# A change to a kernel

A Trainium2 kernel in raw Bass. Each change is traced through the code before it is run; then its result is given, and at the end why.

## The inputs

From the reference program:

~~~python
D_MODEL = 1024
BATCH = 1
SEQ = 1024
DEPTH = 1
DEC_BATCH = 8
DEC_SEQ = 8
PAST_LEN = 1024
PAGE_SIZE = 128
HEAD_DIM = 64
RWKV_HEADS = 4
RWKV_W = RWKV_HEADS * HEAD_DIM
W_LORA = 32
A_LORA = 32
G_LORA = 64
RWKV_PROJ = 3 * RWKV_W + W_LORA + A_LORA + G_LORA
GN_EPS = 64e-5
GMLP_GROUPS = 4
GMLP_W = GMLP_GROUPS * HEAD_DIM
CHUNK = 128
LN_EPS = 1e-5
SB_HEADS = 8
SB_W = SB_HEADS * HEAD_DIM
Q_BLOCK = 128
SB_BIAS_INIT = -6.0
D_MIX = RWKV_W + GMLP_W + SB_W
P_TOTAL = RWKV_PROJ + 2 * GMLP_W + 3 * SB_W
N_GROUPS = 4
EXPERTS_PER_GROUP = 4
N_EXPERTS = N_GROUPS * EXPERTS_PER_GROUP
TOP_K = 2
D_EXPERT = 256
N_MOD = 6
RMS_EPS = 1e-6
kernel_name = "hymba_rwkv7_gmlp_stickbreak_hmoe_step"
~~~

The reference program's inputs, by name, type and shape:

~~~text
x_prompt: float32 [1, 1024, 1024]
x_sample: float32 [8, 8, 1024]
cache_k: float32 [1, 80, 128, 8, 64]
cache_v: float32 [1, 80, 128, 8, 64]
page_table: int32 [8, 8]
state_rwkv: float32 [1, 8, 4, 64, 64]
state_rwkv_shift: float32 [1, 8, 896]
c_prompt: float32 [1, 1024]
c_sample: float32 [8, 1024]
norm1_g: float32 [1, 1024]
norm2_g: float32 [1, 1024]
w_mod: float32 [1, 1024, 6144]
b_mod: float32 [1, 6144]
w_in: float32 [1, 1024, 2944]
rwkv_mu: float32 [1, 896]
rwkv_w0: float32 [1, 256]
rwkv_w_up: float32 [1, 32, 256]
rwkv_a0: float32 [1, 256]
rwkv_a_up: float32 [1, 32, 256]
rwkv_g_up: float32 [1, 64, 256]
rwkv_k_k: float32 [1, 256]
rwkv_k_a: float32 [1, 256]
rwkv_r_k: float32 [1, 4, 64]
rwkv_ln_g: float32 [1, 256]
rwkv_ln_b: float32 [1, 256]
gmlp_ln_g: float32 [1, 256]
gmlp_ln_b: float32 [1, 256]
gmlp_ws: float32 [1, 4, 128, 128]
gmlp_bs: float32 [1, 4, 128]
sb_bias: float32 [1, 8]
w_out: float32 [1, 1024, 1024]
router_g_w: float32 [1, 1024, 4]
router_g_b: float32 [1, 4]
router_e_w: float32 [1, 1024, 16]
router_e_b: float32 [1, 16]
exp_wg: float32 [1, 16, 1024, 256]
exp_wu: float32 [1, 16, 1024, 256]
exp_wd: float32 [1, 16, 256, 1024]
final_g: float32 [1024]
~~~

## The kernel

This version passes the check below. Parts that the changes do not touch are left out, as marked.

~~~python
from contextlib import ExitStack
import numpy as np
import concourse.bass as bass
from concourse import mybir
F32 = mybir.dt.float32
I32 = mybir.dt.int32
U32 = mybir.dt.uint32
ALU = mybir.AluOpType
ACT = mybir.ActivationFunctionType
AXX = mybir.AxisListType.X
P = 128
D = 1024
KT = D // P
SEQ, SB, ST = 1024, 8, 8
NS = SB * ST
TOK = SEQ + NS
NT = SEQ // P
COLS = ((0, 512), (512, 1024), (1024, TOK))
HD = 64
# ... lines 20 to 22 left out
GW, GG = 256, 4
SBW, SH = 512, 8
OG = RPROJ
OQ = OG + 2 * GW
PAGE, NPAGE = 128, 8
# ... lines 28 to 33 stand in the diff
DECAY = float(np.exp(-0.5))
def each(eng, n, body, unroll=2):
    full = n // unroll
    if full > 1:
        with eng.Fori(0, full) as i:
# ... lines 39 to 45 left out
def ahead(eng, n, front, back, lead=1, back_first=False):
# ... lines 47 to 49 left out
    def both(t, u, r):
        if back_first:
            back(t, u, r)
        front(t + lead, (u + lead) % 2, r + (u + lead) // 2)
        if not back_first:
            back(t, u, r)
# ... lines 56 to 60 left out
def wait_apart(eng, sem, value, passed):
    eng.wait_ge(sem, value)
    eng.sem_inc(passed, 1)
class Phase:
    passed = []
# ... lines 66 to 70 left out
    def __exit__(self, *_):
        self.passed.extend(self.semaphores)
# ... lines 73 to 76 left out
    def clear_passed(self):
        if self.passed:
            self.nc.clear_and_free_semaphores(list(self.passed))
            self.passed.clear()
    def sb(self, name, shape, dt=F32):
        return self.ctx.enter_context(self.nc.sbuf_tensor(f"{self.name}_{name}", shape, dt))
    def ps(self, name, shape, dt=F32):
        return self.ctx.enter_context(self.nc.psum_tensor(f"{self.name}_{name}", shape, dt))
    def sem(self, name):
        self.semaphores.append(self.nc.alloc_semaphore(name=f"{self.name}_{name}"))
        return self.semaphores[-1]
def bc(ap, axis, n):
    return ap.unsqueeze(axis).to_broadcast([*ap.shape[:axis], n, *ap.shape[axis:]])
def constants(nc, ph, keep):
    ident, head_ones, neg_from, neg_ones = (keep[k] for k in ("ident", "head_ones", "neg_from", "neg_ones"))
    built = ph.sem("const_built")
    def build(pool):
        def fill(ap, value):
            nc.gpsimd.memset(ap, value).then_inc(built, 1)
        for at, half in enumerate((0, HD)):
            fill(head_ones[half:half + HD, half:half + HD], 1.0)
            pool.wait_ge(built, 2 * at + 1)
            fill(head_ones[half:half + HD, HD - half:P - half], 0.0)
            pool.wait_ge(built, 2 * at + 2)
# ... lines 101 to 104 left out
        pool.wait_ge(built, 8)
        nc.gpsimd.affine_select(out=ident[:, :], in_=ident[:, :], compare_op=ALU.not_equal, fill=1.0,
                                base=0, pattern=[[-1, P]], channel_multiplier=1).then_inc(built, 1)
        nc.gpsimd.affine_select(out=neg_from[:, :], in_=neg_from[:, :], compare_op=ALU.is_ge, fill=0.0,
                                base=0, pattern=[[-1, P]], channel_multiplier=1).then_inc(built, 1)
        pool.wait_ge(built, 10)
# ... lines 111 to 121 left out
def front(nc, T, keep):
    hT, v_sb, v_g, R, c_T, ident = (keep[x_] for x_ in ("hT", "v_sb", "v_g", "R", "c_T", "ident"))
    MR, RING, QUADS = SB + 1, 4, P // MOD_M
# ... lines 125 to 129 left out
    with Phase(nc, "fr") as ph:
# ... lines 131 to 137 left out
        rows = ph.sb("sums", [P, MOD_COLS])
# ... lines 139 to 142 left out
        build, built = constants(nc, ph, keep)
        names = ("c_loaded bias_loaded silu_done c_turned cT_zeroed cT_ready sq_done ms_done rt_done rstd_done scaled turned "
                 "h_kept mod_step rows_kept mod_turned mod_ready h_by_dve h_by_act s_scaled s_ready v_done vg_kept vs_kept")
        s = {x_: ph.sem(x_) for x_ in names.split()}
        x_loaded = [ph.sem(f"x_loaded{n}") for n in range(NT + 1)]
        w_loaded = [ph.sem(f"w_loaded{u}") for u in range(RING)]
        wv_loaded = ph.sem("wv_loaded")
# ... lines 150 to 153 left out
        with ph.block() as block:
# ... lines 155 to 178 left out
            def _(pool):
                build(pool)
                h_s = hT[:, :, SEQ:TOK].rearrange("p k (b t) -> p k b t", b=SB)
                pool.wait_ge(s["h_kept"], NT + 1)
                pool.wait_ge(s["mod_ready"], 2)
                for k in range(KT):
                    last = nc.gpsimd.tensor_tensor(h_s[:, k, :, :], h_s[:, k, :, :], bc(gain_T[:, k, 0:SB], 2, ST), ALU.mult)
                last.then_inc(s["s_scaled"], 1)
                pool.wait_ge(s["s_scaled"], 1)
                for k in range(KT):
                    last = nc.gpsimd.tensor_tensor(h_s[:, k, :, :], h_s[:, k, :, :], bc(shift_T[:, k, 0:SB], 2, ST), ALU.add)
                last.then_inc(s["s_ready"], 1)
# ... lines 191 to 219 left out
            def _(pe):
                pe.wait_ge(built, 10)
# ... lines 222 to 224 left out
                nc.tensor.transpose(ps_c[:, KT, 0:KT], g_rows[:, :], ident[0:KT, 0:KT]).then_inc(s["c_turned"], 1)
# ... lines 226 to 322 left out
def chunk_masks(nc, pool, keep, built):
    masks, own, I2, ident = (keep[x_] for x_ in ("masks", "own", "I2", "ident"))
    count = [0]
    def step(ins):
        count[0] += 1
        ins.then_inc(built, 1)
        pool.wait_ge(built, count[0])
    def select(ap, op, base, pattern, mult):
        step(nc.gpsimd.affine_select(out=ap, in_=ap, compare_op=op, fill=0.0, base=base, pattern=pattern,
                                     channel_multiplier=mult))
    for h in range(2):
        rows = slice(h * HD, h * HD + HD)
# ... lines 335 to 340 left out
        for ap, pattern in ((masks["s"][rows, :, :], [[0, 3], [-ST, SB], [0, ST]]), (own[rows, :], [[-ST, SB]])):
# ... lines 342 to 345 left out
def rwkv_project(nc, T, keep, mod_rows):
    hT, R, B, ends, gates = (keep[x_] for x_ in ("hT", "R", "B", "ends", "rwkv_g"))
    mT, c_T, head_ones, ident, last_rows = (keep[x_] for x_ in ("mT", "c_T", "head_ones", "ident", "last_rows"))
# ... lines 349 to 358 left out
    for at in ((6, 1), (6, 2)):
        mods_at.pop(at)
    for at in ((3, 2), (4, 2), (5, 2)):
# ... lines 362 to 369 left out
    with Phase(nc, "rp") as ph:
# ... lines 371 to 400 left out
        with ph.block() as block:
# ... lines 402 to 454 left out
            def _(pool):
                chunk_masks(nc, pool, keep, s["masks_built"])
# ... lines 457 to 632 left out
            def _(dve):
                V = nc.vector
                count = [0]
                def step(ins):
                    count[0] += 1
                    ins.then_inc(s["did"], 1)
                    dve.wait_ge(s["did"], count[0])
# ... lines 640 to 728 left out
def rwkv_chunks(nc, T, keep):
    gates = keep["rwkv_g"]
    R, B, mT, ends = keep["R"], keep["B"], keep["mT"], keep["ends"]
# ... lines 732 to 735 left out
    L_, N_ = 0, 1
# ... lines 737 to 742 left out
    with Phase(nc, "rc") as ph:
        RING = 3
# ... lines 745 to 752 left out
        S, S_sum = ph.sb("S", [P, 2, 2, C]), ph.sb("S_sum", [P, 2, C])
# ... lines 754 to 773 left out
        with ph.block() as block:
# ... lines 775 to 798 left out
            def _(pe):
# ... lines 800 to 857 left out
                def square(n, k):
                    L, N = pw[:, (k - 1) % RING, L_, :, :], pw[:, (k - 1) % RING, N_, :, :]
# ... lines 860 to 1101 left out
                    def step(i, ins):
                        ins.then_inc(g["normed"], 1)
                        dve.wait_ge(g["normed"], STEPS_OF_NORM * n + i)
# ... lines 1105 to 1223 left out
def gated_mlp(nc, T, keep):
    hT, mT, v_g, ident = keep["hT"], keep["mT"], keep["v_g"], keep["ident"]
    G = GG * NT
    parts = [(slice(0, P), slice(0, NT), G, 0), (slice(0, NS), slice(NT, NT + 1), GG, 1)]
    with Phase(nc, "gm") as ph:
# ... lines 1229 to 1242 left out
        def groups(t, part, size=None):
            rows, tiles, n, _ = part
            return t[rows, tiles, :].rearrange("p t (g c) -> p (t g) c", c=HD)
        with ph.block() as block:
# ... lines 1247 to 1266 left out
            def _(pool):
                nc.gpsimd.memset(ws_s[:, :, :], 0.0).then_inc(zeroed, 1)
                pool.wait_ge(loaded, 16 * (3 + 2 * GG + SB))
                nc.gpsimd.affine_select(out=ws[:, :, :], in_=ws[:, :, :], compare_op=ALU.is_ge, fill=0.0, base=0,
                                        pattern=[[0, GG], [-1, P]], channel_multiplier=1).then_inc(masked, 1)
                nc.gpsimd.affine_select(out=ws_s[:, :, :], in_=ws_s[:, :, :], compare_op=ALU.is_ge, fill=0.0, base=0,
                                        pattern=[[0, GG], [-1, NS]], channel_multiplier=1).then_inc(masked, 1)
# ... lines 1274 to 1304 left out
            def _(act):
                for rows, tiles, _, _ in parts:
                    nc.scalar.activation(v_g[rows, tiles, :], v_g[rows, tiles, :], ACT.Gelu_apprx_tanh).then_inc(gelus, 1)
                for i, (rows, _, n, _) in enumerate(parts):
                    act.wait_ge(did, LN_STEPS // 2 * i + 6)
                    nc.scalar.activation(st[2][rows, i, 0:n], st[1][rows, i, 0:n], ACT.Sqrt).then_inc(rooted, 1)
                for f, ps in enumerate((ps_u, ps_u1)):
                    act.wait_ge(u_done, f + 1)
                    nc.scalar.activation(mT[:, 2 + f, :], ps[:, 0:TOK], ACT.Gelu_apprx_tanh).then_inc(u_kept, 1)
                act.wait_ge(turned, 1)
                nc.scalar.activation(wsT[:, :, :].rearrange("p g t -> p (g t)"), ps_s[:, :], ACT.Copy).then_inc(turned_kept, 1)
                nc.scalar.activation(ws_sT[:, :, :].rearrange("p g t -> p (g t)"), ps_u[0:NS, 0:GG * NS],
                                     ACT.Copy).then_inc(turned_kept, 1)
            @block.vector
            def _(dve):
                count = [0]
                def step(ins):
                    count[0] += 1
                    ins.then_inc(did, 1)
                    dve.wait_ge(did, count[0])
                for i, part in enumerate(parts):
                    rows, tiles, n, _ = part
# ... lines 1327 to 1353 left out
def attention(nc, T, keep):
    hT, mT, v_sb, v_new, qs, ks = (keep[x_] for x_ in ("hT", "mT", "v_sb", "v_new", "qs", "ks"))
    ident = keep["ident"]
# ... lines 1357 to 1360 left out
    HALVES = [slice(0, HD), slice(HD, P)]
# ... lines 1362 to 1371 left out
    turned_at, count = {}, 0
# ... lines 1373 to 1381 left out
    with Phase(nc, "at") as ph:
# ... lines 1383 to 1399 left out
        with ph.block() as block:
# ... lines 1401 to 1428 left out
            def _(pool):
                nc.gpsimd.tensor_copy(v_new[:, :], v_sb[0:NS, NT, :])
                def mask(n, h):
                    at = slice(tile_of(n) * P, tile_of(n) * P + P)
                    pool.wait_ge(g["z_read"], 2 * first_chunk[n] + h + 1)
                    for t, fill in ((free[n % 2][:, h, at], 1.0), (A[:, n % 2, h, at], 0.0)):
                        last = nc.gpsimd.affine_select(out=t, in_=t, compare_op=ALU.is_gt, fill=fill, base=0, pattern=[[-1, P]],
                                                       channel_multiplier=1)
                    last.then_inc(g["masked"], 1)
                for n in range(UNITS):
                    for h in range(2):
                        mask(n, h)
# ... lines 1441 to 1620 left out
def sampled_attention(nc, T, keep):
    mT, v_new, qs, ks = keep["mT"], keep["v_new"], keep["qs"], keep["ks"]
    ident = keep["ident"]
# ... lines 1624 to 1629 left out
    with Phase(nc, "sa") as ph:
# ... lines 1631 to 1656 left out
        with ph.block() as block:
            @block.sync
            def _(sp):
                sp.wait_ge(g["bias_zeroed"], 1)
                for h in range(SH):
                    at = h // 2 * GROUP + h % 2 * ST
                    sp.dma_start(bias[at:at + ST, :], T["sb_bias"][:, h:h + 1].to_broadcast([ST, 1])).then_inc(g["bias_loaded"], 16)
                def load_keys(b, half):
                    sp.wait_ge(g["turned"], (b - 2) * NPAGE + (half + 1) * HALF)
                    load_half(sp, T["cache_k"], k[b % 2][:, half * HALF:(half + 1) * HALF, :], table, b, half, k_loaded[b % 2][half])
                for b in range(2, SB):
                    for half in range(2):
                        load_keys(b, half)
                for n in range(EARLY, EARLY + 2):
                    at = PROJECT_ORDER[n] * P
                    sp.dma_start(keep["rp_w"][:, n % 2, :, :], T["w_in"].rearrange("(k p) n -> p k n", p=P)[:, :, at:at + P]).then_inc(keep["rp_w_loaded"][n % 2], 16)
            @block.gpsimd
            def _(pool):
                def load_values(b, half):
                    i = 2 * b + half
                    if i >= V_SLOTS:
                        pool.wait_ge(g["values_done"], i - V_SLOTS + 1)
                    load_half(pool, T["cache_v"], v[i % V_SLOTS], table, b, half, v_loaded[i % V_SLOTS])
                nc.gpsimd.memset(bias[:, :], 0.0).then_inc(g["bias_zeroed"], 1)
                nc.gpsimd.iota(row_i[:, :], pattern=[[0, 1]], base=0, channel_multiplier=1).then_inc(g["counted"], 1)
                nc.gpsimd.iota(step_i[:, :], pattern=[[1, ST]], base=0, channel_multiplier=0).then_inc(g["counted"], 1)
                for b in range(SB):
                    for half in range(2):
                        load_values(b, half)
# ... lines 1686 to 1798 left out
            def _(dve):
                V = nc.vector
                count = [0]
                def step(ins):
                    count[0] += 1
                    ins.then_inc(g["ready"], 1)
                    dve.wait_ge(g["ready"], count[0])
# ... lines 1806 to 1858 left out
                def keep_output(b):
                    dve.wait_ge(g["y_turned"], b + 1)
                    for x_ in range(2):
                        rows, at = slice(x_ * HD, x_ * HD + HD), slice(x_ * ST, (x_ + 1) * ST)
                        V.tensor_tensor(mT[rows, KT - FT:KT, SEQ + b * ST:SEQ + (b + 1) * ST], ps_o[rows, :, at],
                                        y_new[rows, :, b, at], ALU.add).then_inc(g["y_kept"], 1)
# ... lines 1865 to 1879 left out
def out_project(nc, T, keep, mod_rows, h2_rows):
    mT, x1, logits, ident = keep["mT"], keep["x1"], keep["logits"], keep["ident"]
    NL = NGR + NE
    with Phase(nc, "op") as ph:
# ... lines 1884 to 1899 left out
        s = {x_: ph.sem(x_) for x_ in names.split()}
        stored = keep["h2_stored"]
        x_loaded = [ph.sem(f"x_loaded{x_}") for x_ in range(2)]
        with ph.block() as block:
            @block.sync
            def _(sp):
                x_tiles = T["x_prompt"].rearrange("(n p) d -> p n d", p=P)
                load_mod(sp, gate["p"], mod_rows, 2, s["gate_loaded"])
                sp.dma_start(x1[:, 0:2, :], x_tiles[:, 0:2, :]).then_inc(x_loaded[0], 16)
# ... lines 1909 to 1913 left out
                sp.dma_start(x1[:, 2:NT, :], x_tiles[:, 2:NT, :]).then_inc(x_loaded[1], 16)
                sp.dma_start(x1[0:NS, NT, :], T["x_sample"]).then_inc(x_loaded[1], 16)
# ... lines 1916 to 1918 left out
                def store(n, u, r):
                    m = rows_of(n)
                    sp.wait_ge(s["h2_done"], n + 1)
                    sp.dma_start(h2_rows[bass.ds(n * P, m), :], h2[0:m, u, :]).then_inc(stored[u], 16)
                each(sp, NT + 1, store)
            @block.gpsimd
            def _(pool):
                nc.gpsimd.memset(wr[:, :, :], 0.0).then_inc(s["padded"], 1)
                pool.sem_inc(s["product_done"], 2)
                def stage(n, u, r):
                    m = rows_of(n)
                    pool.wait_ge(s["product_done"], n + 1)
                    nc.gpsimd.tensor_copy(m_t[:, u, :, 0:m], mT[:, :, bass.ds(n * P, m)]).then_inc(s["staged"], 1)
# ... lines 1932 to 1939 left out
            def _(pe):
# ... lines 1941 to 1982 left out
                def both(n, u, r, first=False, sampled=False):
                    turn(n, u)
                    if not first:
                        add(n - 1)
                    if sampled:
                        product_sampled(n + 2, u)
                        route(n, u)
                        return
                    product(n + 2, u, 0)
                    route(n, u)
                    product(n + 2, u, 1)
# ... lines 1994 to 2009 left out
            def _(act):
# ... lines 2011 to 2013 left out
                act.sem_inc(s["ht_kept"], 1)
                act.sem_inc(s["groups_kept"], 1)
# ... lines 2016 to 2031 left out
                def both(n, u, r):
                    evacuate(n, u, r)
                    stats(n + 1, (u + 1) % 2, r)
                    keep_groups(n)
# ... lines 2036 to 2046 left out
            def _(dve):
                dve.sem_inc(s["gated_done"], 2)
                for u in range(2):
                    dve.sem_inc(stored[u], 16)
                dve.sem_inc(s["logits_kept"], 1)
                dve.sem_inc(s["routed"], 1)
                nc.vector.memset(logits[:, NT, :], 0.0).then_inc(s["gains"], 1)
# ... lines 2054 to 2064 left out
                def norm(n, u, r):
# ... lines 2066 to 2091 left out
                    dve.wait_ge(stored[u], r * 16 + 16)
# ... lines 2093 to 2096 left out
                def keep_logits(n, u, r):
                    m = rows_of(n)
                    dve.wait_ge(s["routed"], n + 2)
                    nc.vector.tensor_tensor(logits[0:m, bass.ds(n, 1), :].squeeze(1), ps_l[0:m, 0:NL], br[0:m, :],
# ... lines 2101 to 2113 stand in the diff
        eng.wait_ge(keep["routed"], 1)
        return eng.value_load(unit_expert[0:1, EU:EU + 1], min_val=ROUNDS_MIN - 1, max_val=ROUNDS - 1)
    def unit_of(u, r, last):
        return r + last + 1 if u else r
    def rounds(eng, last, first, body):
        with eng.Fori(first, ROUNDS - 1) as r:
            with eng.If(last > r):
                body(r)
    with Phase(nc, "ex") as ph:
        low_first = ph.sb("low_first", [P, EG])
# ... lines 2124 to 2130 stand in the diff
        picks = ph.sb("picks", [P, N, 2, EG])
        tmp = ph.sb("tmp", [P, N, NGR, EG])
        chosen, place = ph.sb("chosen", [P, N * 2, NE]), ph.sb("place", [P, N * 2, NE])
        run, same = ph.sb("run", [P, NE, N * 2 + 1]), ph.sb("same", [P, NE, N * 2 + 1])
        counts = ph.sb("counts", [P, NE, N * 2 + 1])
        tiles, first = ph.sb("tiles", [P, NE]), ph.sb("first", [P, NE])
        cmp1, cmp2, cmp3 = ph.sb("cmp1", [P, NE, MAX_TILES]), ph.sb("cmp2", [P, NE, NE]), ph.sb("cmp3", [P, EU, NE])
        slot_f, expert_f = ph.sb("slot_f", [P, N * 2]), ph.sb("expert_f", [P, EU + 1])
        slot_i, part_i = ph.sb("slot_i", [P, N * 2], I32), ph.sb("part_i", [P, 2, N * 2], I32)
        part_f = ph.sb("part_f", [P, 2, N * 2])
        unit_token, row_hot = ph.sb("unit_token", [P, N * 2, EU]), ph.sb("row_hot", [P, N * 2, UNIT])
        used, cmp4 = ph.sb("used", [P, 1]), ph.sb("cmp4", [P, EU // 2 - 1])
        iota_i, iota_j, iota_r = ph.sb("iota_i", [P, EU], I32), ph.sb("iota_j", [P, MAX_TILES], I32), ph.sb("iota_r", [P, UNIT], I32)
# ... lines 2144 to 2154 stand in the diff
        ps_tokens = ps_h[:, :, :].rearrange("p k c -> p (k c)")[:, 0:EU]
# ... lines 2156 to 2162 stand in the diff
            @block.sync
            def _(sp):
                last = last_round(sp)
                def expert_of(unit):
                    return sp.value_load(unit_expert[0:1, bass.ds(unit, 1)], min_val=0, max_val=NE - 1)
# ... lines 2168 to 2176 left out
                def load_w1(u, r):
                    def load_half(e, half, loaded):
                        ks = slice(half * (KT // 2), (half + 1) * (KT // 2))
                        for x_, name in enumerate(("exp_wg", "exp_wu")):
                            sp.dma_start(w1[:, u, x_, ks, :],
                                         T[name][bass.ds(e, 1), :, :].squeeze(0).rearrange("(p k) f -> p k f", k=KT)[:, ks, :]).then_inc(loaded, 16)
                    def load(e):
                        load_half(e, 0, w1_loaded[u])
                        wait_apart(sp, s["gu_done"], r * 2 + u + 1, s["passed"])
                        load_half(e, 1, w1_rest[u])
                    def skip():
                        sp.sem_inc(w1_loaded[u], 32)
                        wait_apart(sp, s["gu_done"], r * 2 + u + 1, s["passed"])
                        sp.sem_inc(w1_rest[u], 32)
                    wait_apart(sp, s["gu_half"], r * 2 + u + 1, s["passed"])
                    unless_held(u, r, load, skip)
                def load_wd(u, r):
# ... lines 2194 to 2196 left out
                    wait_apart(sp, s["down_done"], r * 2 + u + 1, s["passed"])
                    unless_held(u, r, load, lambda: sp.sem_inc(wd_loaded[u], 16))
                def both(r):
                    load_w1(1, r)
                    load_wd(0, r)
                    load_w1(0, r + 1)
                    load_wd(1, r)
                load_w1(0, 0)
                both(0)
                rounds(sp, last, 1, both)
# ... lines 2207 to 2258 stand in the diff
                pe.wait_ge(did, HOT)
                for n in range(N):
                    for c in range(2):
# ... lines 2262 to 2267 left out
                pe.sem_inc(s["turned"], 1)
                pe.sem_inc(s["gu_half"], 2)
                pe.sem_inc(s["gu_done"], 2)
                pe.sem_inc(s["down_done"], 2)
                def turn(r):
                    pe.wait_ge(s["gathered"], r * 16 + 16)
                    wait_apart(pe, s["x_kept"], r + 1, s["turn_passed"])
# ... lines 2275 to 2297 left out
                def down(i, u, r):
                    pe.wait_ge(wd_loaded[u], r * 16 + 16)
                    pe.wait_ge(s["hid_kept"], i + 2)
                    pe.wait_ge(s["y_kept"], i + 1)
                    for k in range(FK):
                        for x_, rows in enumerate(HALVES):
                            final = nc.tensor.matmul(ps_y[rows, u, :], hid_T[:, k, :], wd[:, u, k, x_ * (D // 2):(x_ + 1) * (D // 2)],
                                                    start=(k == 0), stop=(k == FK - 1))
                    final.then_inc(s["down_done"], 1)
# ... lines 2307 to 2313 stand in the diff
                    for u in range(2):
                        i = r * 2 + u
                        down(i, u, r)
                        turn_hidden(i + 1, (u + 1) % 2)
                        gate_up(i + 2, u, r + 1)
# ... lines 2319 to 2323 left out
            def _(act):
                for i, (t, after) in enumerate(((gl, 6), (el, 16))):
                    act.wait_ge(did, after)
                    nc.scalar.activation(t[:, :, :], t[:, :, :], ACT.Exp).then_inc(exped, 1)
# ... lines 2328 to 2358 stand in the diff
                def step(ins):
                    count[0] += 1
                    ins.then_inc(did, 1)
                    dve.wait_ge(did, count[0])
# ... lines 2363 to 2394 left out
                assert count[0] == PICKED, count[0]
                step(V.tensor_tensor(two[:, :], gates[:, :, 0], gates[:, :, 1], ALU.add))
# ... lines 2397 to 2407 stand in the diff
                step(V.tensor_tensor_scan(backward(run), backward(same), backward(counts), 0.0, ALU.mult, ALU.add))
                step(V.tensor_tensor(cmp1[:, :, :], bc(run[:, :, 0], 2, MAX_TILES), bc(starts[:, :], 1, NE), ALU.is_gt))
                step(V.tensor_reduce(tiles[:, :], cmp1[:, :, :], axis=AXX, op=ALU.add))
                step(V.tensor_tensor(cmp2[:, :, :], bc(tiles[:, :], 1, NE), experts_before[:, :, :], ALU.mult))
                step(V.tensor_reduce(first[:, :], cmp2[:, :, :], axis=AXX, op=ALU.add))
                by_choice = lambda ap: ap.rearrange("p e n -> p n e")
                step(V.tensor_tensor(place[:, :, :], by_choice(run[:, :, 1:]), by_choice(ps_before), ALU.subtract))
                step(V.scalar_tensor_tensor(place[:, :, :], bc(first[:, :], 1, 2 * N), float(UNIT), place[:, :, :], ALU.mult, ALU.add))
# ... lines 2416 to 2431 stand in the diff
                step(V.tensor_scalar(expert_f[:, 0:EU], expert_f[:, 0:EU], -1.0, None, ALU.add))
                step(V.tensor_reduce(used[:, :], tiles[:, :], axis=AXX, op=ALU.add))
                step(V.tensor_tensor(cmp4[:, :], used[:, :].to_broadcast([P, EU // 2 - 1]),
                                     tiles_at[:, :].rearrange("p (t u) -> p t u", u=2)[:, 1:, 0], ALU.is_gt))
                step(V.tensor_reduce(expert_f[:, EU:EU + 1], cmp4[:, :], axis=AXX, op=ALU.add))
                step(V.tensor_copy(unit_expert[:, :], expert_f[:, :]))
                assert count[0] == EXPERT, count[0]
# ... lines 2439 to 2445 stand in the diff
                dve.sem_inc(s["hid_turned"], 2)
                def keep_x(r):
# ... lines 2448 to 2450 left out
                def up(i, u):
                    dve.wait_ge(s["gu_done"], i + 3)
                    dve.wait_ge(s["hid_turned"], i + 1)
                    nc.vector.tensor_copy(hid[UNIT:P, u, :], ps_g[UNIT:P, u, 0:DE]).then_inc(s["upped"], 1)
                def keep_hidden(i):
                    dve.wait_ge(s["hid_turned"], i + 3)
                    dve.wait_ge(s["down_done"], i + 2)
# ... lines 2458 to 2464 stand in the diff
                def both(r):
                    keep_x(r + 1)
                    keep_hidden(r * 2 + 1)
                    up(r * 2 + 2, 0)
                    keep_hidden(r * 2 + 2)
# ... lines 2470 to 2487 stand in the diff
        diag = ph.sb("diag", [P, 4, 2, P])
        mixed, squares = ph.sb("mixed", [P, 2, D]), ph.sb("squares", [P, D])
# ... lines 2490 to 2493 left out
        s = {x_: ph.sem(x_) for x_ in names.split()}
        gathered = keep["gathered"]
# ... lines 2496 to 2504 stand in the diff
                    m = rows_of(n)
                    sp.wait_ge(s["y_done"], n + 1)
                    out = T["y_sample"] if m == NS else y_tiles[n, :, :]
                    sp.dma_start(out, y[0:m, n % 2, :]).then_inc(stored[n % 2], 16)
                for u in range(2):
                    sp.wait_ge(stored[u], 16 * len(range(u, NT + 1, 2)))
            @block.tensor
            def _(pe):
                for n in range(NT + 1):
                    m = rows_of(n)
                    pe.wait_ge(gathered[n], 32)
                    pe.wait_ge(s["weighted"], 2 * n + 2)
                    if n >= 4:
                        pe.wait_ge(s["mixed"], n - 3)
                    for half in range(2):
                        at = slice(half * (D // 2), (half + 1) * (D // 2))
                        for c in range(2):
                            last = nc.tensor.matmul(ps[0:m, n % 4, at], diag[0:m, n % 4, c, 0:m], rows_at(n)[0:m, c, at],
                                                    start=(c == 0), stop=(c == 1))
                    last.then_inc(s["added"], 1)
            @block.scalar
            def _(act):
                nc.scalar.preload_act_table(ACT.Sqrt)
                def weigh(n):
# ... lines 2529 to 2531 left out
                    for c in range(2):
                        nc.scalar.activation(diag[0:m, n % 4, c, 0:m], ident[0:m, 0:m], ACT.Copy,
                                             scale=gates[0:m, n, c:c + 1]).then_inc(s["weighted"], 1)
                def stats(n):
# ... lines 2536 to 2539 left out
                    nc.scalar.activation(squares[0:m, :], x1[0:m, n, :], ACT.Square, accum_out=ss[0:m, n:n + 1]).then_inc(s["sq_done"], 1)
# ... lines 2541 to 2549 left out
            def _(dve):
                dve.wait_ge(keep["gate2_loaded"], (2 + SB) * 16)
                def add(n):
# ... lines 2553 to 2559 left out
                    nc.vector.tensor_tensor(x1[0:m, n, :], x1[0:m, n, :], mixed[0:m, n % 2, :], ALU.add).then_inc(s["summed"], 1)
                def norm(n):
# ... lines 2562 to 2568 left out
                    if n >= 2:
                        dve.wait_ge(stored[n % 2], 16 * (n // 2))
# ... lines 2571 to 2577 left out
                norm(NT - 1)
                norm(NT)
def build(nc, T, scratch):
# ... lines 2581 to 2587 stand in the diff
        keep["mT"], keep["hT"] = whole.sb("mT", [P, KT, TOK]), whole.sb("hT", [P, KT, TOK])
        keep["w_out"] = keep["hT"][:, :, :].rearrange("p k t -> p (k t)")[:, 0:KT * D].rearrange("p (k d) -> p k d", k=KT)
        keep["w_out_loaded"] = [whole.sem(f"w_out_loaded{x_}") for x_ in range(2)]
        keep["c_T"] = whole.sb("c_T", [P, KT, MOD_M])
        keep["ones"] = whole.sb("ones", [1, MOD_M])
        keep["v_stored"], keep["h2_stored"] = whole.sem("v_stored"), [whole.sem(f"h2_stored{u}") for u in range(2)]
        with Phase(nc, "rwkv") as rw:
            keep["R"], keep["B"] = rw.sb("R", [P, RF, TOK]), rw.sb("B", [P, 2, 2, TOK])
# ... lines 2596 to 2598 left out
            keep["last_rows"], keep["shift_stored"] = rw.sb("last_rows", [SB + 1, RF, P]), rw.sem("shift_stored")
            with Phase(nc, "kv") as kv:
# ... lines 2601 to 2603 left out
                keep["table"], keep["table_loaded"] = kv.sb("table", [1, SB * NPAGE], I32), kv.sem("table_loaded")
                keep["pages"] = [t[:, 0:NPAGE * SBW].rearrange("p (n c) -> p n c", n=NPAGE) for t in (
                    keep["R"][:, :, :].rearrange("p f t -> p (f t)"), keep["B"][:, :, :, :].rearrange("p x f t -> p (x f t)"))]
                keep["k_loaded"] = [[kv.sem(f"k_loaded{u}{half}") for half in range(2)] for u in range(2)]
                with Phase(nc, "mix") as mix:
                    keep["v_sb"] = mix.sb("v_sb", [P, NT + 1, SBW])
                    keep["v_g"] = mix.sb("v_g", [P, NT + 1, GW])
                    keep["w_u_loaded"], keep["at_w_loaded"] = mix.sem("w_u_loaded"), [mix.sem(f"at_w_loaded{x_}") for x_ in range(2)]
# ... lines 2612 to 2615 left out
                keep["rp_w"], keep["rp_w_loaded"] = kv.sb("rp_w", [P, 2, KT, P]), [kv.sem(f"rp_w_loaded{u}") for u in range(2)]
                sampled_attention(nc, T, keep)
                rwkv_project(nc, T, keep, mod_rows)
# ... lines 2619 to 2625 stand in the diff
        keep["final"], keep["gate2_loaded"] = whole.sb("final", [P, D]), whole.sem("gate2_loaded")
# ... lines 2627 to 2633 stand in the diff
INPUTS = ['x_prompt', 'x_sample', 'cache_k', 'cache_v', 'page_table', 'state_rwkv', 'state_rwkv_shift', 'c_prompt',
          'c_sample', 'norm1_g', 'norm2_g', 'w_mod', 'b_mod', 'w_in', 'rwkv_mu', 'rwkv_w0', 'rwkv_w_up', 'rwkv_a0',
# ... lines 2636 to 2650 left out
def program(nc, inputs):
    arrays, T = {}, {}
# ... lines 2653 to 2656 left out
        T[name] = nc.dram_tensor(f"in_{name}", a.shape, mybir.dt.from_np(a.dtype), kind="ExternalInput").ap()
    for name, shape, _ in OUTPUTS:
        T[name] = nc.dram_tensor(f"out_{name}", shape, F32, kind="ExternalOutput").ap()
    def scratch(name, shape, dt=F32):
        return nc.dram_tensor(name, tuple(shape), dt, kind="Internal").ap()
# ... lines 2662 to 2670 left out
~~~

## The check

Each version is built for the chip and then run in the instruction-level simulator with its race detector on. The run must end, and the outputs must be finite and agree with the reference within bounds. A version can fail by a data race, a semaphore race, a deadlock, NaN or inf, wrong values, a read of memory that it has not written, or a refusal by the build. The simulator fills memory that was never written with NaN and refuses most reads of bytes that still belong to an earlier tile.

## Change 1, to the kernel above

~~~diff
--- before.py
+++ after.py
@@ -28,6 +28,7 @@
 NE, DE, NGR = 16, 256, 4
 UNIT = 64
 EU = -(-((2 * TOK + NE * (UNIT - 1)) // UNIT) // 2) * 2
+SPARE_ROWS = EU * P
 C = 64
 NC = SEQ // C
 RMS_EPS, GN_EPS, LN_EPS = 1e-6, 64e-5, 1e-5
@@ -2101,13 +2102,13 @@
                                             ALU.add).then_inc(s["logits_kept"], 1)
                 ahead(dve, NT + 1, norm, keep_logits)
 def experts(nc, T, keep, mod_rows, h2_rows, slot_rows):
-    logits, slots, gates, neg_ones = keep["logits"], keep["slots"], keep["gates"], keep["neg_ones"]
+    logits, gates, neg_ones = keep["logits"], keep["gates"], keep["neg_ones"]
     ident, unit_expert = keep["ident"], keep["expert"]
     N, EG = NT + 1, NE // NGR
     MAX_TILES = -(-TOK // UNIT)
     FK, ROUNDS = DE // P, EU // 2
     HALVES = [slice(0, UNIT), slice(UNIT, P)]
-    PICKED, PLACED, HOT, EXPERT = 34, 54, 61, 68
+    PICKED, PLACED, HOT, EXPERT = 34, 53, 59, 66
     ROUNDS_MIN = (2 * TOK // UNIT + 1) // 2
     LOG_UNIT = UNIT.bit_length() - 1
     def last_round(eng):
@@ -2124,7 +2125,7 @@
         before = ph.sb("before", [P, P])
         experts_before = ph.sb("experts_before", [P, NE, NE])
         starts, tiles_at, rows_at = ph.sb("starts", [P, MAX_TILES]), ph.sb("tiles_at", [P, EU]), ph.sb("rows_at", [P, UNIT])
-        token_i, token_f = ph.sb("token_i", [P, N], I32), ph.sb("token_f", [P, N])
+        token_i, token_f = ph.sb("token_i", [P, N, 2], I32), ph.sb("token_f", [P, N, 2])
         gl, el = ph.sb("gl", [P, N, EG]), ph.sb("el", [P, N, EG])
         top, total, pg, two = (ph.sb(x_, [P, N]) for x_ in ("top", "total", "pg", "two"))
         key, pick_g = ph.sb("key", [P, N, EG]), ph.sb("pick_g", [P, N, EG])
@@ -2144,11 +2145,13 @@
         flat = lambda t, size: t[:, :, :].rearrange("p k t -> p (k t)")[:, 0:size]
         w1 = flat(keep["mT"], 4 * KT * DE).rearrange("p (u x k f) -> p u x k f", u=2, x=2, k=KT)
         wd = flat(keep["hT"], 2 * FK * D).rearrange("p (u k d) -> p u k d", u=2, k=FK)
-        token, here = ph.sb("token", [P, EU], U32), ph.sb("here", [P, 1], U32)
+        token, here = ph.sb("token", [P, ROUNDS], U32), ph.sb("here", [P, 1], U32)
+        spare_i, spare_f, place_at = ph.sb("spare_i", [P, EU], I32), ph.sb("spare_f", [P, EU]), ph.sb("place_at", [P, EU])
+        second, number, held = (ph.sb(x_, [P, EU]) for x_ in ("second", "number", "held"))
+        dest, there = ph.sb("dest", [P, EU], U32), [ph.sb(f"there{u}", [P, 1], U32) for u in range(2)]
         x, xt = ph.sb("x", [P, D]), ph.sb("xt", [P, KT, P])
         hid, hid_T = ph.sb("hid", [P, 2, DE]), ph.sb("hid_T", [P, FK, UNIT])
-        y, zeros = ph.sb("y", [P, 2, D // 2]), ph.sb("zeros", [P, D])
-        zeros_ready, zeros_stored = ph.sem("zeros_ready"), ph.sem("zeros_stored")
+        y = ph.sb("y", [P, 2, D // 2])
         ps_x, ps_g = ph.ps("ps_x", [P, KT, P]), ph.ps("ps_g", [P, 2, 2 * DE])
         ps_h, ps_y = ph.ps("ps_h", [P, FK, P]), ph.ps("ps_y", [P, 2, D // 2])
         ps_before, ps_total = (ps_y[:, x_, 0:NE * N * 2].rearrange("p (e n) -> p e n", e=NE) for x_ in range(2))
@@ -2156,7 +2159,7 @@
         built, did, exped, counted, tabled = (ph.sem(x_) for x_ in ("built", "did", "exped", "counted", "tabled"))
         keep["routed"] = ph.sem("routed")
         names = ("turned x_kept tokens_kept here gu_half gu_done gated upped hid_turned half_kept hid_kept down_done y_kept "
-                 "gathered passed turn_passed x_free all_stored")
+                 "gathered passed turn_passed x_free y_passed all_stored there dest_made")
         s = {x_: ph.sem(x_) for x_ in names.split()}
         w1_loaded, w1_rest, wd_loaded, stored = ([ph.sem(f"{x_}{u}") for u in range(2)] for x_ in ("w1_loaded", "w1_rest", "wd_loaded", "stored"))
         with ph.block() as block:
@@ -2207,52 +2210,60 @@
                 load_w1(1, last)
                 load_wd(0, last)
                 load_wd(1, last)
-                sp.wait_ge(zeros_ready, 1)
-                with sp.Fori(ROUNDS_MIN, ROUNDS) as r:
-                    with sp.If(r > last):
-                        sp.dma_start(slot_rows[bass.ds(r * 2 * UNIT, 2 * UNIT), :], zeros[:, :]).then_inc(zeros_stored, 16)
-                    with sp.Else():
-                        sp.sem_inc(zeros_stored, 16)
-                sp.wait_ge(zeros_stored, (ROUNDS - ROUNDS_MIN) * 16)
+                for u in range(2):
+                    wait_apart(sp, stored[u], last * 16 + 16, s["all_stored"])
+                sp.wait_ge(s["all_stored"], 2)
+                load_rows(sp, keep, slot_rows)
             @block.gpsimd
             def _(pool):
                 nc.gpsimd.memset(before[:, :], -1.0).then_inc(built, 1)
                 nc.gpsimd.memset(experts_before[:, :, :], 1.0).then_inc(built, 1)
-                nc.gpsimd.iota(token_i[:, :], pattern=[[P, N]], base=0, channel_multiplier=1).then_inc(built, 1)
+                nc.gpsimd.iota(token_i[:, :, :], pattern=[[P, N], [TOK, 2]], base=1, channel_multiplier=1).then_inc(built, 1)
                 nc.gpsimd.iota(iota_i[:, :], pattern=[[1, EU]], base=0, channel_multiplier=0).then_inc(built, 1)
                 nc.gpsimd.iota(iota_j[:, :], pattern=[[UNIT, MAX_TILES]], base=0, channel_multiplier=0).then_inc(built, 1)
                 nc.gpsimd.iota(iota_r[:, :], pattern=[[1, UNIT]], base=0, channel_multiplier=0).then_inc(built, 1)
-                pool.wait_ge(built, 6)
+                nc.gpsimd.iota(spare_i[:, :], pattern=[[P, EU]], base=0, channel_multiplier=1).then_inc(built, 1)
+                pool.wait_ge(built, 7)
                 nc.gpsimd.affine_select(out=before[:, :], in_=before[:, :], compare_op=ALU.is_gt, fill=0.0, base=0,
                                         pattern=[[1, P]], channel_multiplier=-1).then_inc(built, 1)
                 nc.gpsimd.affine_select(out=experts_before[:, :, :], in_=experts_before[:, :, :], compare_op=ALU.is_gt,
                                         fill=0.0, base=0, pattern=[[1, NE], [-1, NE]], channel_multiplier=0).then_inc(built, 1)
                 nc.gpsimd.memset(same[:, :, :], 1.0).then_inc(built, 1)
-                pool.wait_ge(built, 9)
+                pool.wait_ge(built, 10)
                 nc.gpsimd.memset(same[:, :, 2 * N:], 0.0).then_inc(built, 1)
                 nc.gpsimd.memset(counts[:, :, 2 * N:], 0.0).then_inc(built, 1)
                 last = last_round(pool)
                 pool.wait_ge(keep["h2_stored"][0], 16 + 16 * (NT // 2 + 1))
                 pool.wait_ge(keep["h2_stored"][1], 16 + 16 * (NT // 2))
-                pool.wait_ge(s["tokens_kept"], 1)
+                pool.wait_ge(s["tokens_kept"], 2)
                 def gather(r):
                     wait_apart(pool, s["turned"], r + 1, s["x_free"])
-                    for u, rows in enumerate(HALVES):
-                        nc.gpsimd.tensor_copy(here[rows, :], token[rows, bass.ds(unit_of(u, r, last), 1)]).then_inc(s["here"], 1)
-                    wait_apart(pool, s["here"], r * 2 + 2, s["x_free"])
+                    nc.gpsimd.tensor_copy(here[:, :], token[:, bass.ds(r, 1)]).then_inc(s["here"], 1)
+                    wait_apart(pool, s["here"], r + 1, s["x_free"])
                     nc.gpsimd.indirect_dma_start(x[:, :], None, h2_rows, bass.IndirectOffsetOnAxis(
                         ap=here[:, 0:1], axis=0)).then_inc(s["gathered"], 16)
+                pool.sem_inc(s["there"], 2)
+                def scatter(u, r, count):
+                    wait_apart(pool, s["y_kept"], count, s["y_passed"])
+                    nc.gpsimd.tensor_copy(there[u][:, :], dest[:, bass.ds(unit_of(u, r, last), 1)]).then_inc(s["there"], 1)
+                    wait_apart(pool, s["there"], count, s["y_passed"])
+                    nc.gpsimd.indirect_dma_start(slot_rows, bass.IndirectOffsetOnAxis(ap=there[u][:, 0:1], axis=0),
+                                                 y[:, u, :], None).then_inc(stored[u], 16)
                 gather(0)
-                nc.gpsimd.memset(zeros[:, :], 0.0).then_inc(zeros_ready, 1)
-                pool.wait_ge(zeros_ready, 1)
-                rounds(pool, last, 1, gather)
-                gather(last)
-                pool.wait_ge(s["all_stored"], 2)
-                pool.wait_ge(zeros_stored, (ROUNDS - ROUNDS_MIN) * 16)
-                gather_rows(nc, keep, slot_rows, range(GATHERED_FIRST))
+                gather(1)
+                pool.wait_ge(s["dest_made"], 1)
+                with pool.Fori(0, ROUNDS - 2) as r:
+                    with pool.If(last > r + 1):
+                        gather(r + 2)
+                        for u in range(2):
+                            scatter(u, r, r * 2 + u + 3)
+                for u in range(2):
+                    scatter(u, last - 1, last * 2 + u + 1)
+                for u in range(2):
+                    scatter(u, last, last * 2 + u + 3)
             @block.tensor
             def _(pe):
-                pe.wait_ge(built, 8)
+                pe.wait_ge(built, 9)
                 pe.wait_ge(did, PICKED)
                 for out, w in ((ps_before, before), (ps_total, neg_ones)):
                     nc.tensor.matmul(out, w[:, :], chosen[:, :, :].rearrange("p n e -> p e n"), start=True, stop=True).then_inc(counted, 1)
@@ -2307,7 +2318,7 @@
                 turn(0)
                 gate_up(0, 0, 0)
                 gate_up(1, 1, 0)
-                pe.wait_ge(s["tokens_kept"], 1)
+                pe.wait_ge(s["tokens_kept"], 2)
                 turn_hidden(0, 0)
                 def both(r):
                     turn(r + 1)
@@ -2328,31 +2339,25 @@
                 last = last_round(act)
                 act.sem_inc(s["y_kept"], 2)
                 act.sem_inc(s["gated"], 2)
-                for u in range(2):
-                    act.sem_inc(stored[u], 32)
                 def front(i, u, r):
                     act.wait_ge(s["gu_done"], i + 3)
                     act.wait_ge(s["hid_turned"], i + 1)
                     nc.scalar.activation(hid[0:UNIT, u, :], ps_g[0:UNIT, u, 0:DE], ACT.Silu).then_inc(s["gated"], 1)
                 def back(i, u, r):
                     act.wait_ge(s["down_done"], i + 3)
-                    act.wait_ge(stored[u], r * 32 + 32)
+                    if not (isinstance(r, int) and r == 0):
+                        act.wait_ge(stored[u], r * 16)
                     nc.scalar.activation(y[:, u, :], ps_y[:, u, :], ACT.Copy).then_inc(s["y_kept"], 1)
-                    act.wait_ge(s["y_kept"], i + 3)
-                    for x_, rows in enumerate(HALVES):
-                        act.dma_start(slot_rows[bass.ds(unit_of(u, r, last) * UNIT, UNIT), x_ * (D // 2):(x_ + 1) * (D // 2)],
-                                      y[rows, u, :]).then_inc(stored[u], 16)
                 def both(r):
                     for u in range(2):
                         back(r * 2 + u, u, r)
                         front(r * 2 + u + 2, u, r + 1)
                 front(0, 0, 0)
                 front(1, 1, 0)
-                rounds(act, last, 0, both)
+                both(0)
+                rounds(act, last, 1, both)
                 back(last * 2, 0, last)
                 back(last * 2 + 1, 1, last)
-                for u in range(2):
-                    wait_apart(act, stored[u], last * 32 + 64, s["all_stored"])
             @block.vector
             def _(dve):
                 count = [0]
@@ -2397,11 +2402,11 @@
                 step(V.tensor_tensor(two[:, :], two[:, :], total[:, :], ALU.mult))
                 step(V.reciprocal(pg[:, :], two[:, :]))
                 step(V.tensor_tensor(gates[:, :, :], gates[:, :, :], bc(pg[:, :], 2, 2), ALU.mult))
-                dve.wait_ge(built, 11)
+                dve.wait_ge(built, 12)
                 step(V.tensor_copy(starts[:, :], iota_j[:, :]))
                 step(V.tensor_copy(tiles_at[:, :], iota_i[:, :]))
                 step(V.tensor_copy(rows_at[:, :], iota_r[:, :]))
-                step(V.tensor_copy(token_f[:, :], token_i[:, :]))
+                step(V.tensor_copy(token_f[:, :, :], token_i[:, :, :]))
                 dve.wait_ge(counted, 2)
                 step(V.tensor_scalar(counts[:, :, 0:2 * N], ps_total, -1.0, None, ALU.mult))
                 backward = lambda t: t[:, :, :].rearrange("p e n -> p (e n)")[:, ::-1]
@@ -2416,16 +2421,14 @@
                 step(V.tensor_tensor(place[:, :, :], place[:, :, :], chosen[:, :, :], ALU.mult))
                 step(V.tensor_reduce(slot_f[:, :], place[:, :, :], axis=AXX, op=ALU.add))
                 step(V.tensor_copy(slot_i[:, :], slot_f[:, :]))
-                step(V.tensor_copy(slots[:, :], slot_f[:, :]))
                 assert count[0] == PLACED, count[0]
                 step(V.tensor_scalar(part_i[:, 0, :], slot_i[:, :], LOG_UNIT, None, ALU.logical_shift_right))
                 step(V.tensor_scalar(part_i[:, 1, :], slot_i[:, :], UNIT - 1, None, ALU.bitwise_and))
                 step(V.tensor_copy(part_f[:, :, :], part_i[:, :, :]))
                 step(V.tensor_tensor(row_hot[:, :, :], bc(part_f[:, 1, :], 2, UNIT), bc(rows_at[:, :], 1, 2 * N), ALU.is_equal))
                 step(V.tensor_tensor(unit_token[:, :, :], bc(part_f[:, 0, :], 2, EU), bc(tiles_at[:, :], 1, 2 * N), ALU.is_equal))
-                for c in range(2):
-                    mine = unit_token[:, :, :].rearrange("p (n c) u -> p n c u", c=2)[:, :, c, :]
-                    step(V.tensor_tensor(mine, mine, bc(token_f[:, :], 2, EU), ALU.mult))
+                numbers = token_f[:, :, :].rearrange("p n c -> p (n c)")
+                step(V.tensor_tensor(unit_token[:, :, :], unit_token[:, :, :], bc(numbers, 2, EU), ALU.mult))
                 assert count[0] == HOT, count[0]
                 step(V.tensor_tensor(cmp3[:, :, :], bc(tiles_at[:, :], 2, NE), bc(first[:, :], 1, EU), ALU.is_ge))
                 step(V.tensor_reduce(expert_f[:, 0:EU], cmp3[:, :, :], axis=AXX, op=ALU.add))
@@ -2439,7 +2442,10 @@
                 dve.sem_inc(keep["routed"], 1)
                 last = last_round(dve)
                 dve.wait_ge(tabled, 1)
-                V.tensor_copy(token[:, :], ps_tokens).then_inc(s["tokens_kept"], 1)
+                step(V.tensor_scalar(second[:, :], ps_tokens, float(TOK) + 0.5, -float(TOK), ALU.is_gt, ALU.mult))
+                step(V.tensor_tensor(number[:, :], second[:, :], ps_tokens, ALU.add))
+                for rows, units in zip(HALVES, (slice(0, ROUNDS), bass.ds(last + 1, ROUNDS))):
+                    V.tensor_scalar(token[rows, :], number[rows, units], -1.0, 0.0, ALU.add, ALU.max).then_inc(s["tokens_kept"], 1)
                 dve.sem_inc(s["x_kept"], 1)
                 dve.sem_inc(s["upped"], 2)
                 dve.sem_inc(s["hid_kept"], 1)
@@ -2458,7 +2464,18 @@
                     nc.vector.tensor_copy(hid_T[:, :, :], ps_h[:, :, 0:UNIT]).then_inc(s["half_kept"], 1)
                     dve.wait_ge(s["half_kept"], i + 1)
                     nc.vector.tensor_tensor(hid_T[:, :, :], hid_T[:, :, :], ps_h[:, :, UNIT:P], ALU.mult).then_inc(s["hid_kept"], 1)
+                def make_dest():
+                    for half, rows in enumerate(HALVES):
+                        step(V.memset(place_at[rows, :], float(SPARE_ROWS - 2 + half)))
+                    step(V.tensor_copy(spare_f[:, :], spare_i[:, :]))
+                    step(V.tensor_tensor(place_at[:, :], place_at[:, :], spare_f[:, :], ALU.subtract))
+                    step(V.tensor_scalar(held[:, :], number[:, :], 0.5, None, ALU.is_gt))
+                    step(V.tensor_tensor(number[:, :], number[:, :], second[:, :], ALU.subtract))
+                    step(V.scalar_tensor_tensor(place_at[:, :], number[:, :], 2.0, place_at[:, :], ALU.mult, ALU.add))
+                    step(V.tensor_tensor(place_at[:, :], place_at[:, :], held[:, :], ALU.mult))
+                    V.tensor_tensor(dest[:, :], place_at[:, :], spare_f[:, :], ALU.add).then_inc(s["dest_made"], 1)
                 keep_x(0)
+                make_dest()
                 up(0, 0)
                 up(1, 1)
                 keep_hidden(0)
@@ -2470,18 +2487,18 @@
                     up(r * 2 + 3, 1)
                 rounds(dve, last, 0, both)
                 keep_hidden(last * 2 + 1)
-GATHERED_FIRST = 2
 def token_rows(keep, n):
     of_tile = lambda t, at: t[:, :, :].rearrange("p k t -> p (k t)")[:, at * 2 * D:(at + 1) * 2 * D].rearrange("p (c d) -> p c d", c=2)
     return of_tile(keep["mT"], n) if n < 4 else of_tile(keep["hT"], n - 4) if n < NT else keep["final_rows"][:, :, :]
-def gather_rows(nc, keep, slot_rows, tiles):
-    for n in tiles:
+def load_rows(sp, keep, slot_rows):
+    for n in range(NT + 1):
         m = rows_of(n)
         for c in range(2):
-            nc.gpsimd.indirect_dma_start(token_rows(keep, n)[0:m, c, :], None, slot_rows, bass.IndirectOffsetOnAxis(
-                ap=keep["slots"][0:m, n * 2 + c:n * 2 + c + 1], axis=0)).then_inc(keep["gathered"][n], 16)
-def combine(nc, T, keep, slot_rows):
-    x1, slots, gates, ident = keep["x1"], keep["slots"], keep["gates"], keep["ident"]
+            at = SPARE_ROWS + 2 * (c * TOK + n * P)
+            sp.dma_start(token_rows(keep, n)[0:m, c, :],
+                         slot_rows[at:at + 2 * m, :].rearrange("(t h) d -> t (h d)", h=2)).then_inc(keep["gathered"][n], 16)
+def combine(nc, T, keep):
+    x1, gates, ident = keep["x1"], keep["gates"], keep["ident"]
     gate, final = keep["gate2"], keep["final"]
     with Phase(nc, "cb") as ph:
         rows_at = lambda n: token_rows(keep, n)
@@ -2496,9 +2513,6 @@
         stored = [ph.sem(f"stored{u}") for u in range(2)]
         y_tiles = T["y_prompt"].rearrange("(n p) d -> n p d", p=P)
         with ph.block() as block:
-            @block.gpsimd
-            def _(pool):
-                gather_rows(nc, keep, slot_rows, range(GATHERED_FIRST, NT + 1))
             @block.sync
             def _(sp):
                 for n in range(NT + 1):
@@ -2581,7 +2595,7 @@
     keep = {}
     Phase.passed = []
     mod_rows = scratch("mod_rows", [SB + 1, 6 * D])
-    h2_rows, slot_rows = scratch("h2_rows", [TOK, D]), scratch("slot_rows", [EU * UNIT, D])
+    h2_rows, slot_rows = scratch("h2_rows", [TOK, D]), scratch("slot_rows", [SPARE_ROWS + 2 * 2 * TOK, D // 2])
     with Phase(nc, "all") as whole:
         for name in ("ident", "head_ones", "neg_from", "neg_ones"):
             keep[name] = whole.sb(name, [P, P])
@@ -2619,7 +2633,6 @@
             rwkv_chunks(nc, T, keep)
         keep["x1"] = whole.sb("x1", [P, NT + 1, D])
         keep["logits"] = whole.sb("logits", [P, NT + 1, NGR + NE])
-        keep["slots"] = whole.sb("slots", [P, 2 * (NT + 1)], U32)
         keep["gates"] = whole.sb("gates", [P, NT + 1, 2])
         keep["expert"] = whole.sb("expert", [P, EU + 1], I32)
         keep["gate2"] = {"p": whole.sb("gate2_p", [P, D]), "s": whole.sb("gate2_s", [NS, D])}
@@ -2627,7 +2640,7 @@
         out_project(nc, T, keep, mod_rows, h2_rows)
         keep["final_rows"], keep["gathered"] = whole.sb("final_rows", [P, 2, D]), [whole.sem(f"gathered{n}") for n in range(NT + 1)]
         experts(nc, T, keep, mod_rows, h2_rows, slot_rows)
-        combine(nc, T, keep, slot_rows)
+        combine(nc, T, keep)
     nc.all_engine_barrier()
     whole.clear_passed()
     nc.all_engine_barrier()
~~~

### Trace

1. The hunks, in order.
- `SPARE_ROWS = EU * P`. 2176+1008 = 3184, 3184//64 = 49, so EU = 50, ROUNDS = 25, SPARE_ROWS = 6400.
- `slots` goes; step constants become 34, 53, 59, 66.
- `token_i`/`token_f` become [P, 9, 2]; `token` becomes [P, 25]; new `spare_i, spare_f, place_at, second, number, held, dest, there`; `zeros` and its semaphores go.
- New semaphores `y_passed`, `there`, `dest_made`.
- SP: the zero fill is replaced by waits on `stored` and `load_rows`.
- Pool: seven builders, one copy per gather, new `scatter`, loop rewritten.
- PE: `built` 9, `tokens_kept` 2. ACT: stores removed, `stored` thresholds changed, round 0 peeled.
- DVE: numbering, `token`, `make_dest`.
- `slot_rows` becomes [10752, 512]; `combine` loses its Pool block.

2. Step counts. One step removed before PLACED: 54-1 = 53. After it come shift, and, copy, row_hot, unit_token and one multiply: 53+6 = 59. The next seven steps give 66. All three asserts hold.

3. `built`. Seven builders, wait 7; two affine_selects and the first `same` memset reach 10, wait 10; two memsets reach 12. PE reads `before`, the eighth increment, and waits 9; the Trainium skill calls GpSimd a strict FIFO per core, but also warns that Pool instructions are no barrier between cores. Is 9 safe? Each increment fires when all eight cores have completed that instruction, and each core takes its instructions in order, so `experts_before` completing entails `before` completing. DVE's wait of 12 covers `spare_i` and the rest.

4. Numbers. `token_i[p,n,c]` = 1+p+128n+1088c. `numbers` flattens as n*2+c, the middle index of `unit_token`, so [P,18,50] shapes agree. A filled slot holds 1..2176, an empty one 0. Padding rows of tile 8 depend on the unprinted lines of the picks and the token matmul, which the diff does not touch.

5. `second` = (v > 1088.5) * -1088; `number` = v + second, so 1..1088, or 0 when empty. One PSUM input each, which VectorE may take. `token` = max(number-1, 0), within the 1088 rows of `h2_rows`. The upper half reads `bass.ds(last + 1, ROUNDS)`: last 16 gives 17..41, last 24 gives 25..49, inside 50. So `token[64:, r]` is unit r+last+1, as `unit_of(1, r, last)` requires. Each step waits on `did` before the next reads.

6. May PE overwrite `ps_tokens` in the `ps_h` bank early? Ordered.

7. `make_dest`. place_at = 6398+half - spare; `number - second` restores v; adding 2v, masking by `held` and adding spare gives 6400+2(v-1)+half, or spare = 128u+p when empty. Largest: 6400+4350+1 = 10751, the last row. Every filled (token, choice, half) is distinct, and every empty slot has its own spare row. The skill's rule on repeated scatter indices is therefore kept, within one DMA and across DMAs.

8. `load_rows` reads 6400+2(c*1088+128n), 2m rows, as [m, 1024]: half 0 then half 1, matching `ps_y[rows, u, :]`, where half x holds columns x*512 onward. All 4352 such rows are written, since each token has two choices; spare rows are never read, so dropping the zeros uncovers nothing.

9. Gathers. `turned` starts at 1, so gather(1) waits 2: turn(0) has read `x`, which also means gather(0) is done with `here`. `here` increments once per gather and waits r+1. With last = 16 the loop's If is true for r = 0..14: gathers 2..16, scatters 0..14, then 15 and 16 after it. With last = 24, r = 0..22: gathers to 24, then scatters 23 and 24. None is missed or doubled.

10. Scatters. ACT seeds `y_kept` with 2, so back(i) makes it i+3; count r*2+u+3 matches. The tail counts last*2+u+1 and last*2+u+3 are i+3 for rounds last-1 and last. `there` is seeded with 2 and follows the same numbers. Could `there[u]` be overwritten while the former scatter reads it? scatter(u, r) follows back of round r, which waited `stored[u], r * 16`, all r earlier scatters. The same wait frees `y[:, u, :]`. Only one scatter per `stored[u]` is in flight, so no count can be filled by a mix.

11. Deadlock. Pool at r=0: gather(2) waits turned 3, from turn(1), which opens PE's both(0) and needs gather(1), issued before the loop, and keep_x(0), which precedes `make_dest`. Scatter(0,0) waits back(0), whose `stored` wait is skipped. At r=1: gather(3) needs turn(2), opening both(1), with gather(2) already issued; back(2) needs scatter(0,0). At the end back(2*last) needs last*16, supplied by scatter(last-1), whose y_kept comes from both(last-1). The chain always points backward. ROUNDS_MIN = 17 puts last at 16 or more, so peeling rounds 0 and 1 is sound.

12. SP's early load. `load_rows` overwrites `mT` (w1) and `hT` (wd) before the block ends. SP waits `last * 16 + 16` on both `stored`; those follow y_kept, which follows the last `down`. All gate_up matmuls are earlier on PE, and matmuls complete in program order. The weight loads were consumed by those matmuls. No printed reader remains.

13. `combine` waits `gathered[n], 32`: two DMAs of 16, full count. `gathered` and the destination buffers outlive the phase.

14. Scatter pairs. scatter(0,r) and scatter(1,r) may be in flight together on one DRAM tensor; their rows are disjoint by step 7. A checker treating an indirect write as the whole tensor would object; the old zero fill of rows never gathered hints at whole-tensor treatment of indirect reads. The Trainium skill does not say. At the byte level there is no overlap.

15. Space: `zeros` returns 4096 bytes and `slots` 72; the additions are about 1.5 KiB. It shrinks.

16. No fault follows from the printed lines. The riskiest new access is the pair of concurrent scatters into `slot_rows`, closed by unique rows from `place_at` plus `spare_f`; reuse of `y` and `there` is closed by `act.wait_ge(stored[u], r * 16)`. The forecast is a pass, with a race report on the scatters as the main remaining risk.

Verdict before the run: it passes the check (chance of passing: 71 in 100).

### Result

The version passed the check. It also gave the right result on a Trainium2 chip.

## Why change 1 passed

A near version failed with a data race:

~~~text
RaceCondition: Serialization hazard (Pool instruction with Q7 core 4 reading SBUF partitions 64-79 then Pool instruction with Q7 core 0 reading SBUF partitions 64-79): the earlier instruction completes at semaphore $193 >= 16 and engine Pool has only waited for $193 >= 0 when the current instruction issues; two Q7 cores both reading, or both writing, the same 16 SBUF partitions at the same time can corrupt data and hang the Pool engine (seen on trn2 hardware). Make the Pool engine wait for the earlier instruction's completion before it issues the current one.
Earlier instruction:
[cut]
~~~

From that version to this one (the hunks that bear on the fault; one other is left out):

~~~diff
--- before.py
+++ after.py
@@ -2146,5 +2146,5 @@
         w1 = flat(keep["mT"], 4 * KT * DE).rearrange("p (u x k f) -> p u x k f", u=2, x=2, k=KT)
         wd = flat(keep["hT"], 2 * FK * D).rearrange("p (u k d) -> p u k d", u=2, k=FK)
-        token, here = ph.sb("token", [P, EU], U32), ph.sb("here", [P, 1], U32)
+        token, here = ph.sb("token", [P, ROUNDS], U32), ph.sb("here", [P, 1], U32)
         spare_i, spare_f, place_at = ph.sb("spare_i", [P, EU], I32), ph.sb("spare_f", [P, EU]), ph.sb("place_at", [P, EU])
         second, number, held = (ph.sb(x_, [P, EU]) for x_ in ("second", "number", "held"))
@@ -2236,10 +2236,9 @@
                 pool.wait_ge(keep["h2_stored"][0], 16 + 16 * (NT // 2 + 1))
                 pool.wait_ge(keep["h2_stored"][1], 16 + 16 * (NT // 2))
-                pool.wait_ge(s["tokens_kept"], 1)
+                pool.wait_ge(s["tokens_kept"], 2)
                 def gather(r):
                     wait_apart(pool, s["turned"], r + 1, s["x_free"])
-                    for u, rows in enumerate(HALVES):
-                        nc.gpsimd.tensor_copy(here[rows, :], token[rows, bass.ds(unit_of(u, r, last), 1)]).then_inc(s["here"], 1)
-                    wait_apart(pool, s["here"], r * 2 + 2, s["x_free"])
+                    nc.gpsimd.tensor_copy(here[:, :], token[:, bass.ds(r, 1)]).then_inc(s["here"], 1)
+                    wait_apart(pool, s["here"], r + 1, s["x_free"])
                     nc.gpsimd.indirect_dma_start(x[:, :], None, h2_rows, bass.IndirectOffsetOnAxis(
                         ap=here[:, 0:1], axis=0)).then_inc(s["gathered"], 16)
@@ -2446,5 +2445,6 @@
                 step(V.tensor_scalar(second[:, :], ps_tokens, float(TOK) + 0.5, -float(TOK), ALU.is_gt, ALU.mult))
                 step(V.tensor_tensor(number[:, :], second[:, :], ps_tokens, ALU.add))
-                V.tensor_scalar(token[:, :], number[:, :], -1.0, 0.0, ALU.add, ALU.max).then_inc(s["tokens_kept"], 1)
+                for rows, units in zip(HALVES, (slice(0, ROUNDS), bass.ds(last + 1, ROUNDS))):
+                    V.tensor_scalar(token[rows, :], number[rows, units], -1.0, 0.0, ALU.add, ALU.max).then_inc(s["tokens_kept"], 1)
                 dve.sem_inc(s["x_kept"], 1)
                 dve.sem_inc(s["upped"], 2)
~~~

The riskiest spot is a Pool copy in `gather` issued while a `scatter` is in flight. Pool never waits on `stored[u]` there: at r = 1, `gather(3)` waits for `turned` 4, which does not depend on the round-0 scatters. The line that holds is `nc.gpsimd.tensor_copy(here[:, :], token[:, bass.ds(r, 1)])`: it starts at partition 0, as `there[u][:, :]` does, so partitions 64-79 stay with core 4.

The near version copied `here[rows, :]` from `token[rows, ...]` for each of `HALVES`. The second copy starts at 64, so its core 0 reads 64-79. The message sets that against an earlier instruction's core 4 on the same partitions, complete at 16, with Pool having waited for 0. The earlier instruction is likely a scatter's `indirect_dma_start`, which adds 16 to `stored[u]` and reads all of `there[u]`; the message's instructions are cut.

The rule, two cores never both reading, or both writing, the same 16 partitions unordered, comes from the message. The Trainium skill's GPSIMD page adds that consecutive Pool instructions are no barrier between cores.

The kernel before the change had the half copies too. There `turned` followed `gathered`, so the previous gather had finished, and the stores were issued by `act.dma_start`, with no Pool scatter.

The passing version moves the half split to VectorE, in two writes of `token`, covered by `tokens_kept` 2.

The trace in hindsight. The forecast was right. Steps 5, 7, 10 and 11 carried it: the `token` halves, the unique destination rows, the reuse of `y` and `there`, and the chain of waits.

Recounted: 53, 59, 66; units 17..41 and 25..49; largest row 10751; scatters 0..14, then 15 and 16 for last 16.

The trace applied the Pool core warning only to the builders in step 3, and never asked which core reads which partitions in `gather` after a `scatter`, the danger of the near run. Step 4 rested on left-out lines, step 14 on a guess about whole-tensor treatment; the pass settles that the checker accepts the concurrent scatters, and the chip run gave right results.

To carry over. When Pool gains an indirect DMA that it does not wait for, check the start partition of every later Pool compute operand: a different start puts another Q7 core on the same 16 partitions, and where both read, or both write, them, it needs a wait for completion.
